# A change to a kernel

A Trainium2 kernel in raw Bass. Each change is traced through the code before it is run; then its result is given, and at the end why.

## The inputs

From the reference program:

~~~python
D_MODEL = 2048
BATCH = 1
SEQ = 256
DEPTH = 1
CHUNK = 64
HEAD_DIM = 64
N_HEADS_SWA = 16
N_KV_SWA = 4
N_HEADS_FOX = 16
WINDOW = 128
WINDOW_CHUNKS = WINDOW // CHUNK
Q_BLOCK = 128
ROPE_THETA = 10000.0
D_FF = 5632
CONV_W = 3
EPS = 1e-5
NEG_INF = -1e30
MIX_WIDTH = (N_HEADS_SWA + N_HEADS_FOX) * HEAD_DIM
SWA_Q = N_HEADS_SWA * HEAD_DIM
SWA_KV = N_KV_SWA * HEAD_DIM
FOX_W = N_HEADS_FOX * HEAD_DIM
IN_SPLITS = (SWA_Q, SWA_KV, SWA_KV, FOX_W, FOX_W, FOX_W, N_HEADS_FOX)
IN_WIDTH = SWA_Q + 2 * SWA_KV + 3 * FOX_W + N_HEADS_FOX
kernel_name = "hymba_swa_sink_fox_convffn"
_drawn_inputs = setup_inputs
def setup_inputs(seed: int = 0) -> dict:
    key = jax.random.key(seed)
    ks = jax.random.split(key, 14)
    f32 = jnp.float32
    x = jax.random.normal(ks[0], (BATCH, SEQ, D_MODEL), f32)
    norm_mix = 1.0 + 0.02 * jax.random.normal(ks[1], (DEPTH, D_MODEL), f32)
    w_in = jax.random.normal(ks[2], (DEPTH, D_MODEL, IN_WIDTH), f32) * D_MODEL ** -0.5
    sinks = 0.5 * jax.random.normal(ks[3], (DEPTH, N_HEADS_SWA), f32)
    b_f = jax.random.uniform(ks[4], (DEPTH, N_HEADS_FOX), f32, 1.0, 5.0)
    w_o = jax.random.normal(ks[5], (DEPTH, MIX_WIDTH, D_MODEL), f32) * MIX_WIDTH ** -0.5
    norm_ffn = 1.0 + 0.02 * jax.random.normal(ks[6], (DEPTH, D_MODEL), f32)
    w_up = jax.random.normal(ks[7], (DEPTH, D_MODEL, 2 * D_FF), f32) * D_MODEL ** -0.5
    conv_w = jax.random.normal(ks[8], (DEPTH, CONV_W, 2 * D_FF), f32) * CONV_W ** -0.5
    conv_b = 0.01 * jax.random.normal(ks[9], (DEPTH, 2 * D_FF), f32)
    w_down = jax.random.normal(ks[10], (DEPTH, D_FF, D_MODEL), f32) * D_FF ** -0.5
    norm_final = 1.0 + 0.02 * jax.random.normal(ks[11], (D_MODEL,), f32)
    return {"x": x, "norm_mix": norm_mix, "w_in": w_in, "sinks": sinks, "b_f": b_f,
            "w_o": w_o, "norm_ffn": norm_ffn, "w_up": w_up, "conv_w": conv_w,
            "conv_b": conv_b, "w_down": w_down, "norm_final": norm_final}
def setup_inputs(seed=0):
    import zlib
    import numpy as np
    out = dict(_drawn_inputs(seed))
    spreads = {}
    factors = {'norm_mix': 5.78, 'sinks': 8.0, 'norm_ffn': 3.85, 'conv_b': 8.0, 'norm_final': 2.909}
    for name, (base, spread) in spreads.items():
        noise = np.random.default_rng([zlib.crc32(name.encode()), seed]).standard_normal(out[name].shape)
        drawn = base * np.exp(spread * noise) if base else spread * noise
        out[name] = __import__('jax').numpy.asarray(drawn.astype(out[name].dtype))
    for name, factor in factors.items():
        out[name] = (out[name] * factor).astype(out[name].dtype)
    return out
~~~

## The kernel

This version passes the check below. Parts that the changes do not touch are left out, as marked.

~~~python
import numpy as np
import concourse.bass as bass
from concourse import mybir
from contextlib import ExitStack
F32 = mybir.dt.float32
R32 = mybir.dt.float32r
ALU = mybir.AluOpType
ACT = mybir.ActivationFunctionType
AX = mybir.AxisListType
P = 128
D = 2048
S = 256
KB = D // P
MT = S // P
HD = 64
# ... lines 16 to 18 left out
FB = F // P
# ... lines 20 to 31 left out
UP_PAIRS = FB // 4
QUAD_STEPS = 8
UP_DVE_STEPS = 10
GROUPS = D // 512
# ... lines 36 to 39 left out
T_WO = T_QUAD + QUADS * QUAD_TILES
PAIRS = KB // 2
T_UP = T_WO + GROUPS * PAIRS
UP_TILES = 8
T_DOWN = T_UP + UP_PAIRS * 2 * UP_TILES
# ... lines 45 to 48 left out
SUMS_AFTER = ((9, 10, 11, 13, 14, 15, 17, 18, 19, 20), (4, 5, 7, 8, 9, 10, 12, 13, 14, 15))
EXTRA = 2
COMBINE = {0: (0,), 1: (1, 2), 2: (3,), 3: (4,)}
A11, A21, A12, A22 = (0, 0), (0, 1), (1, 0), (1, 1)
S2, S4, S3, S1 = range(4)
def down_plan():
    plan = []
    for g in range(2):
        for i, (half, kt) in enumerate((half, kt) for half in range(2) for kt in PLAIN_KT):
            plan.append((g, "plain", half, kt))
            if i in SUMS_AFTER[g]:
                plan += [(g, "sums", part, SUM_KT[SUMS_AFTER[g].index(i)]) for part in range(4)]
    return plan
DOWN = down_plan()
DOWN_END = len(DOWN)
T_END = T_DOWN + DOWN_END
GROUP_END = [max(t for t, d in enumerate(DOWN) if d[0] == g) + 1 for g in range(2)]
SUMS_END = [max(t for t, d in enumerate(DOWN) if d[0] == g and d[1] == "sums") + 1 for g in range(2)]
def sums_index(t):
    return sum(1 for d in DOWN[:t] if d[1] == "sums" and d[2] == 0)
def raw_slot(t):
    return t % RING if t < 4 * RING else (t - 3 * RING) % (RING + EXTRA)
def raw_before(t):
    return [s for s in range(t) if raw_slot(s) == raw_slot(t)]
def slot_loads(t):
    slot = raw_slot(t)
    return (T_DOWN // RING * 16 + (32 if slot % 2 == 0 else 0) if slot < RING else 0) + 16 * (len(raw_before(t)) + 1)
TSUMS = 2 * len(SUM_KT)
TSUM_TURNS = TSUMS // 2
TURN_DMAS = 10
assert TSUMS % 2 == 0
def turn_tile(turn, k):
    first, last = T_WO - 10, T_DOWN - 2
    return first + (turn * TURN_DMAS + k) * (last - first) // (TSUM_TURNS * TURN_DMAS)
WO_ORDER = [(0, 0), (0, 1), (0, 2), (0, 4), (0, 5), (0, 6), (1, 0), (1, 1), (0, 3), (0, 7),
            (1, 2), (1, 4), (1, 5), (1, 6), (1, 3), (1, 7)] + [(n, p) for n in (2, 3) for p in range(PAIRS)]
WO_LAST = [max(s for s, (g, _) in enumerate(WO_ORDER) if g == n) for n in range(GROUPS)]
WO_FIRST = [min(s for s, (g, _) in enumerate(WO_ORDER) if g == n) for n in range(GROUPS)]
BLOCK = 32
SIDE = P // BLOCK
# ... lines 89 to 95 stand in the diff
def squares_of(n, s):
    after = s - WO_LAST[n]
    if not 0 <= after < TURN_TILES:
        return ()
    return range(after * SQUARES_DONE // TURN_TILES, (after + 1) * SQUARES_DONE // TURN_TILES)
NEXT = QUAD_TILES
PE_SCORES = 13
SOFTMAX = 14
DVE_NORM_A = 15
ACT_EXP = {15: 0, NEXT: 1}
DVE_NORM = {NEXT: 0, NEXT + 1: 1}
TURN_A = NEXT + 1
TURN = {NEXT + 2: 0, NEXT + 3: 1}
PE_VALUES = NEXT + 4
EVACUATE = NEXT + 5
JOIN_VALUES = NEXT + 2
BIAS = 10
PARTED = (0, 2)
class Steps:
    def __init__(self, eng, sem):
        self.eng, self.sem, self.base, self.k, self.i, self.per = eng, sem, 0, 0, 0, 0
    def loop(self, i, first, per):
        self.base, self.k = self.base + self.k - first * per, 0
        self.i, self.per = i, per
    def end(self, passes_end):
        assert self.k == self.per, f"steps per pass: {self.k}"
        self.base, self.k, self.i, self.per = self.base + passes_end * self.per, 0, 0, 0
    def done(self, ins):
        ins.then_inc(self.sem, 1)
        self.k += 1
    def wait(self):
        self.eng.wait_ge(self.sem, self.i * self.per + (self.base + self.k))
class Sbuf:
    def __init__(self, nc):
        self.nc, self.cursor = nc, (nc.sbuf_base + 63) // 64 * 64
    def offset(self, remainder):
        self.cursor += (remainder - self.cursor) % 512
    def place(self, name, shape, dt=F32):
        t = self.nc.alloc_sbuf_tensor_at(name, shape, dt, offset=self.cursor)
        self.cursor += (4 * int(np.prod(shape[1:])) + 31) // 32 * 32
        return t
def program(nc, x, norm_mix, w_in, sinks, b_f, w_o, norm_ffn, w_up, conv_w, conv_b, w_down, norm_final,
            ident_c, tri_c, mask_b_c, cos_c, sin_c, out):
    ctx = ExitStack()
    with ctx:
# ... lines 141 to 203 left out
        moved = sb("moved", [P, 4, MT, SIDE, BLOCK])
# ... lines 205 to 231 left out
        tr_ps = ps("tr_ps", [P, 2, 512])
# ... lines 233 to 236 left out
        up_banks = [tr_ps[:, 0:MT], pj[:, 0:MT]]
# ... lines 238 to 245 left out
        hi_done, lo_done, mm_done = sem("hi_done"), sem("lo_done"), sem("mm_done")
# ... lines 247 to 266 left out
        pad_s, moved_s, moved_d, u_s, c0_s, conv_s, silu_s, gated_s, ghi_s, glo_s = (sem(n) for n in (
            "pad_s", "moved_s", "moved_d", "u_s", "c0_s", "conv_s", "silu_s", "gated_s", "ghi_s", "glo_s"))
# ... lines 269 to 293 left out
        rows = flat[:, D:D + 5 * P].rearrange("p (j n) -> p j n", j=5)
# ... lines 295 to 319 left out
        def _(sp):
# ... lines 321 to 330 left out
            for kt in range(4):
                va_slot, ka_slot = 2 * kt % RING, (2 * kt + 1) % RING
                if kt == 0:
                    load_x(0)
                    sp.dma_start(rows[0:KB, 0], norm_mix.rearrange("a (b p) -> (a b) p", p=P)).then_inc(d_nrm, 16)
# ... lines 336 to 357 left out
            with sp.Fori(0, UP_PAIRS) as j:
                for v in range(2):
                    for kt in range(UP_TILES):
                        load(step_of(j, v, UP_TILES, T_UP + kt), kt % RING, wide(raw, kt % RING),
                             wup[kt][:, :, bass.ds(j * 512 + v * F, 512)])
            for t, (g, kind, part, kt) in enumerate(DOWN):
                if t < RING:
                    sp.wait_ge(lo_done, T_DOWN + t - (RING - 1))
                elif raw_before(t):
                    sp.wait_ge(lo_done, T_DOWN + raw_before(t)[-1] + 1)
                else:
                    sp.wait_ge(glo_s, UP_PAIRS)
# ... lines 370 to 391 left out
        def _(pool):
            pool.memset(ones[:], 1.0).then_inc(ones_s, 1)
            pool.wait_ge(d_x[1], 32)
            for j in range(3):
                pool.dma_start(rows[0:2 * FB, 1 + j], conv_w[0, j].rearrange("(b p) -> b p", p=P)).then_inc(d_cnv, 16)
            pool.dma_start(rows[0:2 * FB, 4], conv_b.rearrange("a (b p) -> (a b) p", p=P)).then_inc(d_cnv, 16)
# ... lines 398 to 404 left out
            def one_at_a_time(turn, step, i):
                if 5 * turn + step > 0:
                    pool.wait_ge(t_done[i], 16 * (5 * turn + step))
                pool.wait_ge(mm_done, turn_tile(turn, 2 * step + i))
# ... lines 409 to 463 left out
        def _(act):
            act.dma_start(ident[:], ident_c).then_inc(d_id, 16)
            act.dma_start(rows[KB:2 * KB, 0], norm_ffn.rearrange("a (b p) -> (a b) p", p=P)).then_inc(d_nrm, 16)
            st = Steps(act, act_step)
            def split_hi(t, slot, paired=False):
                act.wait_ge(d_w[slot], (t - slot) * (16 // RING) + (48 if slot % 2 == 0 else 16))
                act.wait_ge(mm_done, t - (RING - 1))
# ... lines 471 to 475 left out
            def split_hi_early(t):
                slot, n = t % RING, SLOT if t % 2 == 0 else TILE
                act.wait_ge(d_w[slot], (t // RING + 1) * (32 if t % 2 == 0 else 16))
                if t >= RING:
                    act.wait_ge(mm_done, t - (RING - 1))
# ... lines 481 to 534 left out
            act.wait_ge(mm_done, T_QUAD - 1)
# ... lines 536 to 544 left out
            act.wait_ge(mm_done, T_QUAD)
# ... lines 546 to 576 left out
            def quad(j, attend):
                for s in range(QUAD_TILES):
                    if s in (8, 12):
                        act.wait_ge(mm_done, j * QUAD_TILES + (T_QUAD + s))
# ... lines 581 to 587 left out
                    if s == 4:
                        act.wait_ge(mm_done, j * QUAD_TILES + (T_QUAD + 4))
# ... lines 590 to 619 left out
                    if s == 15:
                        act.wait_ge(mm_done, j * QUAD_TILES + (T_QUAD + 16))
# ... lines 622 to 639 left out
                attention(s + NEXT, QUADS - 1)
                if s in WO_LAST:
                    y_squares(WO_LAST.index(s))
                if s - TURN_TILES in WO_LAST:
                    y_hi_turned(WO_LAST.index(s - TURN_TILES))
            def root_of_squares(s):
                if s == 1:
                    act.wait_ge(y2_tot, 1)
                    act.activation(root2, tot2, ACT.Sqrt, bias=eps, scale=1.0 / D).then_inc(y2_root, 1)
                if s == 3:
                    act.wait_ge(r2_s, 1)
                    act.dma_start(r2_dram.rearrange("m p -> p m"), r2c, allow_slow_non_contiguous=True).then_inc(r2_out, 16)
                if s == 6:
                    act.wait_ge(r2_out, 16)
                    act.dma_start(r2b[:], r2_dram.rearrange("m p -> (m p)").partition_broadcast(P)).then_inc(d_r2, 16)
            def move_blocks(j, v, first, last, tiles_done):
                act.wait_ge(mm_done, tiles_done)
                if not (isinstance(j, int) and 2 * j + v == 0):
                    act.wait_ge(u_s, step_of(j, v, 2, 0))
                for i in range(first, last):
                    a, b = divmod(i, SIDE)
                    rows = up_banks[v][a * BLOCK:(a + 1) * BLOCK].rearrange("p m (w b i) -> p m w b i", w=4, b=SIDE)[:, :, :, b]
                    ins = act.activation(moved[b * BLOCK:(b + 1) * BLOCK, :, :, a].rearrange("p w m i -> p m w i"), rows, ACT.Copy)
                return ins
            def conv_first(j, v, pair):
                act.wait_ge(u_s, step_of(j, v, 2, pair + 1))
                if pair == 0 and v == 1 and not (isinstance(j, int) and j == 0):
                    act.wait_ge(glo_s, j)
                for w in range(2 * pair, 2 * pair + 2):
                    act.activation(conv_o[:, v, w], ub[:, w, 2:S + 2], ACT.Identity, scale=tap(2, j * 4 + (w + v * FB)),
                                   bias=tap(3, j * 4 + (w + v * FB))).then_inc(c0_s, 1)
            def silu_gate(j):
                act.wait_ge(conv_s, j * 8 + 4)
                gate = conv_o[:, 0].rearrange("p w n -> p (w n)")
                act.activation(gate, gate, ACT.Silu).then_inc(silu_s, 1)
            def gated_hi(j):
                act.wait_ge(gated_s, j + 1)
                act.activation(g_hi[:, bass.ds(j * 4, 4), :].rearrange("p a n -> p (a n)"),
                               conv_o[:, 1].rearrange("p w n -> p (w n)"), ACT.Copy).then_inc(ghi_s, 1)
# ... lines 679 to 688 stand in the diff
                    if v == 1:
                        finish(j, 0, s)
                        if s == 1 and not first:
                            gated_hi(j - 1)
                    elif not first:
                        finish(j - 1, 1, s)
                        if s == 4:
                            silu_gate(j - 1)
                    else:
                        root_of_squares(s)
                        if s + 1 == TURN_TILES:
                            y_hi_turned(GROUPS - 1)
            up_step(0, 0, True)
            up_step(0, 1, True)
            with act.Fori(1, UP_PAIRS) as j:
                up_step(j, 0, False)
                up_step(j, 1, False)
            def squares(n):
                if n > 0:
                    act.wait_ge(zsq_s, n)
                for m in range(MT):
                    act.wait_ge(z_s, 2 * n + (m + 5))
                    ins = act.activation(z_gain[:, m], nat[:, m, n * 512:(n + 1) * 512], ACT.Square,
                                         accum_out=ss3[:, m, n:n + 1])
                ins.then_inc(zsq_s, 1)
            def down_hi(t):
                slot = t % RING
                g, kind, part, kt = DOWN[t]
                c0 = 512 if kind == "sums" and part == 1 else 0
                act.wait_ge(d_w[raw_slot(t)], slot_loads(t))
                act.wait_ge(mm_done, T_DOWN + t - (RING - 1))
                act.activation(hi[:, slot, c0:TILE], down_raw(t)[:, c0:TILE], ACT.Copy).then_inc(hi_done, 1)
            def sums_hi(q):
                act.wait_ge(s_fp, 4 * q + 4)
                act.activation(s_hi[:, q], sums[:, 0:384], ACT.Copy)
                act.activation(g_hi[:, 2 * SUM_KT[q], P:2 * P], sums[:, 384:512], ACT.Copy).then_inc(shi_s, 1)
            last_step = (UP_PAIRS - 1, 1)
            half = SIDE * SIDE // 2
            for t in range(DOWN_END):
# ... lines 728 to 731 left out
                if t < 2:
                    ins = move_blocks(*last_step, t * half // 2, (t + 1) * half // 2, T_DOWN)
                if t == 1:
                    ins.then_inc(moved_s, 1)
                if t == 1:
                    silu_gate(UP_PAIRS - 1)
                if t in (3, 4):
                    conv_first(*last_step, t - 3)
                if t == 7:
                    gated_hi(UP_PAIRS - 1)
                if 0 < t < GROUP_END[0] - SUMS_AHEAD and DOWN[t + SUMS_AHEAD][:3] == (0, "sums", 0):
                    sums_hi(sums_index(t + SUMS_AHEAD))
                for g in range(2):
                    if t == SUMS_END[g]:
                        act.wait_ge(mm_done, T_DOWN + SUMS_END[g])
# ... lines 747 to 768 left out
        def _(dve):
            st = Steps(dve, dve_step)
            def split_lo(t, slot, paired=False):
# ... lines 772 to 777 left out
                n = SLOT if isinstance(t, int) and t < T_QUAD and t % 2 == 0 else TILE
# ... lines 779 to 944 left out
                st.loop(j, 1, QUAD_STEPS)
                quad(j, True)
                st.end(QUADS)
            def make_y(n):
                for m in range(MT):
                    cols = nat[:, m, n * 512:(n + 1) * 512]
                    dve.tensor_tensor(cols, wo_banks[n % 2][m], cols, ALU.add).then_inc(y_s, 1)
            def turn_squares(n, squares):
                dve.wait_ge(y_s, 2 * n + 2)
                for i in squares:
                    a, b = divmod(i, SIDE)
                    rows = nat[a * BLOCK:(a + 1) * BLOCK, :, n * 512:(n + 1) * 512].rearrange(
                        "p m (k b i) -> p m k b i", k=4, b=SIDE)[:, :, :, b]
                    cols = y_turned[n % 2][b * BLOCK:(b + 1) * BLOCK].rearrange(
                        "p k (m a i) -> p m k a i", m=MT, a=SIDE)[:, :, :, a]
                    ins = dve.transpose(cols, rows)
                    if i == SQUARES_DONE - 1:
                        ins.then_inc(yturn_s, 1)
            def y_lo_turned(n):
                for b in range(4):
                    k = 4 * n + b
                    dve.wait_ge(yhi_s, k + 1)
                    dve.scalar_tensor_tensor(act_lo[:, k], y_turned[n % 2][:, b], g2[:, k:k + 1], act_hi[:, k].bitcast(F32),
                                             ALU.mult, ALU.subtract).then_inc(ylo_s, 1)
            for s, (n, pair) in enumerate(WO_ORDER):
                split_lo(T_WO + s + LEAD, (s + LEAD) % RING)
                attention(s + NEXT, QUADS - 1)
                if s in WO_LAST:
                    dve.wait_ge(mm_done, T_WO + s + 1)
                    make_y(n)
                for g in range(GROUPS):
                    if squares_of(g, s):
                        turn_squares(g, squares_of(g, s))
                if s - TURN_TILES in WO_LAST:
                    y_lo_turned(WO_LAST.index(s - TURN_TILES))
            def root_of_squares(s):
                if s == 0:
                    dve.wait_ge(ysq_s, MT * GROUPS)
                    dve.tensor_reduce(tot2, ss2, AX.X, ALU.add).then_inc(y2_tot, 1)
# ... lines 984 to 991 stand in the diff
            def scale_rows():
                st.wait()
                for pair in range(2):
                    rows = ub[:, 2 * pair:2 * pair + 2, 2:S + 2]
                    dve.tensor_tensor(rows, rows, r2b[:].unsqueeze(1).broadcast_to([P, 2, S]), ALU.mult).then_inc(u_s, 1)
            def conv_rest(j, v, pair):
                for w in range(2 * pair, 2 * pair + 2):
                    dve.wait_ge(c0_s, step_of(j, v, 4, w + 1))
                    st.done(dve.scalar_tensor_tensor(conv_o[:, v, w], ub[:, w, 1:S + 1], tap(1, j * 4 + (w + v * FB)),
                                                     conv_o[:, v, w], ALU.mult, ALU.add))
                st.wait()
                for w in range(2 * pair, 2 * pair + 2):
                    dve.scalar_tensor_tensor(conv_o[:, v, w], ub[:, w, 0:S], tap(0, j * 4 + (w + v * FB)),
                                             conv_o[:, v, w], ALU.mult, ALU.add).then_inc(conv_s, 1)
            def gate(j):
                dve.wait_ge(silu_s, j + 1)
                dve.wait_ge(conv_s, j * 8 + 8)
                dve.tensor_tensor(conv_o[:, 1], conv_o[:, 0], conv_o[:, 1], ALU.mult).then_inc(gated_s, 1)
            def gated_lo(j):
                dve.wait_ge(ghi_s, j + 1)
                dve.tensor_tensor(g_lo[:, bass.ds(j * 4, 4), :].rearrange("p a n -> p (a n)"),
                                  conv_o[:, 1].rearrange("p w n -> p (w n)"),
                                  g_hi[:, bass.ds(j * 4, 4), :].rearrange("p a n -> p (a n)").bitcast(F32),
                                  ALU.subtract).then_inc(glo_s, 1)
            def first_tile(s):
                if s == 0:
                    st.done(dve.memset(ub[:, :, 0:2], 0.0))
                if squares_of(GROUPS - 1, WO_TILES + s):
                    turn_squares(GROUPS - 1, squares_of(GROUPS - 1, WO_TILES + s))
                root_of_squares(s)
                if s + 1 == TURN_TILES:
                    y_lo_turned(GROUPS - 1)
                if s == 7:
                    dve.wait_ge(d_r2, 16)
            def up_step(j, v, first):
                p, b = (j, 0) if v == 1 else (j - 1, 1)
# ... lines 1028 to 1035 stand in the diff
                    split_lo(step_of(j, v, UP_TILES, T_UP + s + LEAD), (s + LEAD) % RING)
# ... lines 1037 to 1044 stand in the diff
            up_step(0, 1, True)
            with dve.Fori(1, UP_PAIRS) as j:
                st.loop(j, 1, UP_DVE_STEPS)
                up_step(j, 0, False)
                up_step(j, 1, False)
                st.end(UP_PAIRS)
            def down_lo(t):
                slot = t % RING
                g, kind, part, kt = DOWN[t]
                c0 = 512 if kind == "sums" and part == 1 else 0
                dve.wait_ge(hi_done, T_DOWN + t + 1)
                dve.tensor_tensor(lo[:, slot, c0:TILE], down_raw(t)[:, c0:TILE], hi[:, slot, c0:TILE].bitcast(F32),
                                  ALU.subtract).then_inc(lo_done, 1)
            def add_values(q):
                kt = SUM_KT[q]
                blocks = slice(2 * kt, 2 * kt + 2)
                if q > 0:
                    dve.wait_ge(s_fp, 4 * q)
                dve.wait_ge(glo_s, kt // 2 + 1)
                dve.tensor_tensor(whole[:], g_hi[:, blocks].rearrange("p b n -> p (b n)").bitcast(F32),
                                  g_lo[:, blocks].rearrange("p b n -> p (b n)").bitcast(F32), ALU.add).then_inc(s_fp, 1)
                dve.wait_ge(s_fp, 4 * q + 1)
                if q > 0:
                    dve.wait_ge(slo_s, q)
                dve.tensor_tensor(sums[:, 2 * P:4 * P].rearrange("p (a n) -> p a n", a=2),
                                  whole[:, 0:2 * P].rearrange("p (a n) -> p a n", a=2),
                                  whole[:].rearrange("p (b m n) -> p b m n", b=2, m=2)[:, :, 1], ALU.subtract).then_inc(s_fp, 1)
                dve.wait_ge(s_fp, 4 * q + 2)
                dve.tensor_tensor(sums[:, 0:P], sums[:, 2 * P:3 * P], whole[:, 3 * P:4 * P], ALU.add).then_inc(s_fp, 1)
                dve.wait_ge(s_fp, 4 * q + 3)
                dve.tensor_tensor(sums[:, P:2 * P], whole[:, 2 * P:3 * P], sums[:, 0:P], ALU.subtract).then_inc(s_fp, 1)
            def sums_lo(q):
                dve.wait_ge(shi_s, q + 1)
                dve.tensor_tensor(s_lo[:, q], sums[:, 0:384], s_hi[:, q].bitcast(F32), ALU.subtract)
                dve.tensor_tensor(g_lo[:, 2 * SUM_KT[q], P:2 * P], sums[:, 384:512], g_hi[:, 2 * SUM_KT[q], P:2 * P].bitcast(F32),
                                  ALU.subtract).then_inc(slo_s, 1)
            def combine(g, step):
                whole, sums = wholes[g], sums_of[g]
                c11, c21, c12, c22 = [nat[:, m, (2 * g + n) * 512:(2 * g + n + 1) * 512] for n in range(2) for m in range(2)]
                if step == 0:
                    dve.wait_ge(mm_done, T_DOWN + SUMS_END[g])
                    dve.tensor_tensor(c11, p2, c11, ALU.add).then_inc(comb_s, 1)
                    dve.wait_ge(first_s, g + 1)
                    if g == 0:
                        dve.wait_ge(s_fp, 4 * len(SUM_KT))
                    else:
                        dve.wait_ge(comb_s, 8)
                    dve.tensor_tensor(whole[:], p6, sums[:], ALU.subtract).then_inc(comb_s, 1)
                if step == 1:
                    dve.wait_ge(comb_s, 8 * g + 1)
                    dve.tensor_tensor(c11, c11, sums[:], ALU.add).then_inc(z_s, 1)
                    dve.wait_ge(comb_s, 8 * g + 2)
                    dve.wait_ge(z_s, 4 * g + 5)
                    dve.tensor_tensor(sums[:], whole[:], p7, ALU.subtract).then_inc(comb_s, 1)
                    dve.tensor_tensor(c21, p4, c21, ALU.add).then_inc(comb_s, 1)
                if step == 2:
                    dve.tensor_tensor(c12, c12, whole[:], ALU.add).then_inc(comb_s, 1)
                    dve.wait_ge(comb_s, 8 * g + 4)
                    dve.tensor_tensor(c21, c21, sums[:], ALU.subtract).then_inc(z_s, 1)
                if step == 3:
                    dve.wait_ge(comb_s, 8 * g + 3)
                    dve.tensor_tensor(c22, c22, sums[:], ALU.add).then_inc(comb_s, 1)
                    dve.wait_ge(comb_s, 8 * g + 5)
                    dve.tensor_tensor(c12, p5, c12, ALU.add).then_inc(comb_s, 1)
                if step == 4:
                    dve.wait_ge(comb_s, 8 * g + 6)
                    dve.tensor_tensor(c22, p5, c22, ALU.add).then_inc(comb_s, 1)
            def make_z(n, m):
                cols = nat[:, m, n * 512:(n + 1) * 512]
                dve.tensor_tensor(cols, (p3, p8)[m], cols, ALU.add).then_inc(z_s, 1)
            def gain(n):
                dve.wait_ge(zsq_s, n + 1)
                for m in range(MT):
# ... lines 1118 to 1135 stand in the diff
                    sums_lo(sums_index(t + SUMS_AHEAD - 1))
# ... lines 1137 to 1143 stand in the diff
                    conv_rest(UP_PAIRS - 1, 1, t - 4)
                if t == 6:
                    gate(UP_PAIRS - 1)
                if t == 7:
                    gated_lo(UP_PAIRS - 1)
                for g in range(2):
                    for step in COMBINE.get(t - SUMS_END[g], ()):
                        combine(g, step)
                if t == GROUP_END[0]:
                    dve.wait_ge(mm_done, T_DOWN + GROUP_END[0])
                    dve.wait_ge(comb_s, 8)
                    for m in range(MT):
                        make_z(1, m)
                if t == SUMS_END[1] + 4:
                    dve.wait_ge(d_gf, 16)
                    gain(0)
                if t == SUMS_END[1] + 5:
                    gain(1)
                if t == SUMS_END[1] + 6:
                    gain(2)
                if t == SUMS_END[1] + 7:
                    dve.tensor_reduce(small[:, 26:28], ss3[:, :, 0:3], AX.X, ALU.add).then_inc(z_tot, 1)
                    dve.wait_ge(z_tot, 1)
                    dve.tensor_scalar(part3, small[:, 26:28], 1.0 / D, EPS, ALU.mult, ALU.add).then_inc(part_s, 1)
            dve.wait_ge(comb_s, 16)
            for m in range(MT):
                dve.wait_ge(last_s, m + 1)
                make_z(3, m)
                dve.wait_ge(z_s, 2 * 3 + m + 5)
                st.done(dve.tensor_tensor(z_gain[:, m], nat[:, m, 3 * 512:D], gfin[:, 3 * 512:D], ALU.mult))
                dve.wait_ge(z_root, m + 1)
                dve.reciprocal(r3[:, m:m + 1], root3[:, m:m + 1]).then_inc(z_rms, 1)
                dve.wait_ge(z_rms, m + 4)
                st.wait()
                for c0, c1 in zip(OUT_CUTS[1:3], OUT_CUTS[2:4]):
                    dve.tensor_scalar(nat[:, m, c0:c1], nat[:, m, c0:c1], r3[:, m:m + 1], None, ALU.mult).then_inc(fin_d, 1)
                dve.wait_ge(zsq_s, 4 + m)
                dve.tensor_scalar(nat[:, m, 3 * 512:D], z_gain[:, m], r3[:, m:m + 1], None, ALU.mult).then_inc(fin_d, 1)
        @block.tensor
        def _(pe):
# ... lines 1184 to 1197 left out
            for pr in range(2):
                turn_x_pair(pr)
                if pr == 0:
                    pe.wait_ge(d_nrm, 32)
                    pe.transpose(pj[:, 3, 0:2 * KB], rows[0:2 * KB, 0, :], ident[0:2 * KB, 0:2 * KB]).then_inc(cst_t, 1)
# ... lines 1203 to 1207 left out
            def features(t, slot, pair, kt, first):
                pe.wait_ge(lo_done, t + 1)
                wh, wl = narrow(hi, slot), narrow(lo, slot)
                for c in range(4):
                    k = 4 * kt + c
                    for b in range(2):
                        bank = pj[:, 2 * pair + b]
                        pe.matmul(bank, wh[:, c, b * P:(b + 1) * P], act_both(k),
                                  start=first and c == 0, stop=False, skip_group_check=True)
                        ins = pe.matmul(bank[:, 0:S], wl[:, c, b * P:(b + 1) * P], act_hi[:, k], start=False, stop=True,
                                        skip_group_check=True)
                ins.then_inc(mm_done, 1)
            def tokens(t, slot, kt, first, scores_ready):
                pe.wait_ge(lo_done, t + 1)
                both = side_by_side(slot)
                for c in range(4):
                    for m in range(MT):
                        k, bank, rows = 4 * kt + c, pj[:, 2 + m], slice(m * P, (m + 1) * P)
                        if c == 3 and m == 1 and kt == PE_SCORES % 4:
                            scores_ready()
                        pe.matmul(bank, act_hi[:, k, rows], both[:, c].rearrange("p a n -> p (a n)"),
                                  start=first and c == 0, stop=False, skip_group_check=True)
                        ins = pe.matmul(bank[:, 0:S], act_lo[:, k, rows], both[:, c, 0], start=False, stop=True,
                                        skip_group_check=True)
                ins.then_inc(mm_done, 1)
            def values_and_gates(kt):
# ... lines 1234 to 1248 left out
                ins.then_inc(mm_done, 1)
# ... lines 1250 to 1273 left out
            def scores_a():
                for g, chunks, keys in ((0, (0, 3), (0, 128)), (1, (1, 2), (0, 64))):
                    for p in range(2):
                        for c in range(2):
                            for h in range(2):
                                half, c0 = slice(h * HD, (h + 1) * HD), g * 256 + p * P
                                n = 64 if chunks[c] == 0 else P
                                ins = pe.matmul(sc_ps[c * 64:c * 64 + 64, h, c0:c0 + n],
                                                qa[half, p, chunks[c] * 64:chunks[c] * 64 + 64],
                                                kq[half, keys[c]:keys[c] + n], start=g == 0 and p == 0, stop=True,
                                                skip_group_check=True)
                ins.then_inc(sa_s, 1)
            def scores_fox(p):
                for c0, q0, n in ((0, 0, 128), (128, 128, 256)):
                    for c in range(2):
                        for h in range(2):
                            half = slice(h * HD, (h + 1) * HD)
                            ins = pe.matmul(fox_banks[p][h][c * 64:c * 64 + 64, c0:c0 + n],
                                            qf[half, p, q0 + c * 64:q0 + c * 64 + 64], kf[half, p, 0:n], start=c0 == 0,
# ... lines 1293 to 1330 left out
            def quad(j, attend):
                for s in range(QUAD_TILES):
                    n, kt = divmod(s, 4)
# ... lines 1334 to 1357 left out
                    elif s == 1:
# ... lines 1359 to 1364 left out
                        for m in range(MT):
                            for k in range(m + 1):
                                t0 = 0 if k == m else P
                                for n, part in enumerate((nlf_hi, nlf_lo)):
                                    ins = pe.matmul(tr_ps[:, 0, m * NH:(m + 1) * NH], tri[:, t0:t0 + P], part[:, k],
                                                    start=m == 0 and k == 0 and n == 0, stop=True, skip_group_check=True)
                        ins.then_inc(fcum_ps, 1)
                        pe.wait_ge(d_cnv, 64)
                        for k in range(4):
                            ins = pe.transpose(tr_ps[:, 1, 128 + 88 * k:216 + 88 * k], rows[0:88, 1 + k, :], ident[0:88, 0:88])
                        ins.then_inc(cst_t, 1)
                    if s == PE_SCORES:
                        scores_fox(0)
                        scores_fox(1)
                        scores_a()
            quad(0, False)
            with pe.Fori(1, QUADS) as j:
                quad(j, True)
            for s, (n, pair) in enumerate(WO_ORDER):
                if s == WO_FIRST[0]:
                    pe.wait_ge(expa_s, QUADS)
                if s == WO_FIRST[1]:
                    pe.wait_ge(evac_d, 3 * QUADS + 1)
                    pe.wait_ge(vf_s, QUADS)
                    pe.wait_ge(read_s, 2 * QUADS)
                if s in WO_FIRST[2:]:
                    pe.wait_ge(y_s, 2 * n - 2)
                if (n, pair) == (0, QUADS - 1):
                    pe.wait_ge(mixlo_s, 2 * QUADS - 1)
                if (n, pair) == (0, 2 * QUADS - 1):
                    pe.wait_ge(mixlo_s, 2 * QUADS)
                pe.wait_ge(lo_done, T_WO + s + 1)
                wh, wl = wide(hi, s % RING), wide(lo, s % RING)
                for c in range(2):
                    k = 2 * pair + c
                    for m in range(MT):
                        ins = mm3(wo_banks[n % 2][m], mix_hi[:, k, m * P:(m + 1) * P], mix_lo[:, k, m * P:(m + 1) * P],
                                  wh[:, c], wl[:, c], start=pair == 0 and c == 0)
                ins.then_inc(mm_done, 1)
                attention(s + NEXT, QUADS - 1)
# ... lines 1405 to 1410 stand in the diff
                    if first and v == 0:
                        pe.wait_ge(ylo_s, 2 * s + 2)
                    pe.wait_ge(lo_done, step_of(j, v, UP_TILES, T_UP + s + 1))
                    wh, wl = wide(hi, s % RING), wide(lo, s % RING)
                    for c in range(2):
                        k = 2 * s + c
                        for m in range(MT):
                            ins = mm3(up_banks[v][:, m], act_hi[:, k, m * P:(m + 1) * P], act_lo[:, k, m * P:(m + 1) * P],
                                      wh[:, c], wl[:, c], start=k == 0)
                    ins.then_inc(mm_done, 1)
            up_step(0, 0, True)
            up_step(0, 1, True)
            with pe.Fori(1, UP_PAIRS) as j:
                up_step(j, 0, False)
                up_step(j, 1, False)
            def down_mm(bank, a_hi, a_lo, slot, c, start):
                cols = slice(c * 512, (c + 1) * 512)
                return mm3(bank, a_hi, a_lo, hi[:, slot, cols], lo[:, slot, cols], start=start)
            def down(t, tiles):
                g, kind, half, kt = DOWN[t]
                for c in range(2):
                    for m in tiles:
                        b, cols = 2 * kt + c, slice(m * P, (m + 1) * P)
                        bank = ((p2, p4), (p3, p8))[half][m]
                        first = kt == 0 and c == 0 and (half, m) != (1, 0)
                        ins = down_mm(bank, g_hi[:, b, cols], g_lo[:, b, cols], t % RING, c, first)
                return ins
            def down_sums(t):
                g, kind, part, kt = DOWN[t]
                q, slot = sums_index(t - part) % len(SUM_KT), t % RING
                def g_part(a):
                    b, m = a
                    return g_hi[:, 2 * kt + b, m * P:(m + 1) * P], g_lo[:, 2 * kt + b, m * P:(m + 1) * P]
                def s_part(i):
                    if i == S1:
                        return g_part(A21)
                    return s_hi[:, q, i * P:(i + 1) * P], s_lo[:, q, i * P:(i + 1) * P]
                if part == 0:
                    down_mm(p1, *g_part(A11), slot, 0, q == 0)
                    ins = down_mm(p2, *g_part(A12), slot, 1, False)
                elif part == 1:
                    ins = down_mm(p3, *s_part(S4), slot, 1, q == 0)
                elif part == 2:
                    down_mm(p5, *s_part(S1), slot, 0, q == 0)
                    ins = down_mm(p7, *s_part(S3), slot, 1, q == 0)
                else:
                    down_mm(p4, *g_part(A22), slot, 0, False)
                    ins = down_mm(p6, *s_part(S2), slot, 1, q == 0)
                return ins
            for t in range(DOWN_END - LAST):
                g, kind, part, kt = DOWN[t]
                if g == 0:
                    pe.wait_ge(glo_s, kt // 2 + 1)
                if t == GROUP_END[0]:
                    pe.wait_ge(comb_s, 4)
# ... lines 1466 to 1472 stand in the diff
                if g == 0 and kind == "sums" and part == 1:
                    pe.wait_ge(slo_s, SUM_KT.index(kt) + 1)
                pe.wait_ge(lo_done, T_DOWN + t + 1)
                if kind == "plain":
                    ins = down(t, range(MT))
                else:
                    ins = down_sums(t)
                ins.then_inc(mm_done, 1)
            for m in range(MT):
                for t in range(DOWN_END - LAST, DOWN_END):
                    if m == 0:
                        pe.wait_ge(lo_done, T_DOWN + t + 1)
                    ins = down(t, [m])
                ins.then_inc(last_s, 1)
def constants():
    pos = np.arange(S)
    inv = (1.0 / (np.float32(10000.0) ** (np.arange(HD // 2, dtype=np.float32) * np.float32(2.0 / HD)))).astype(np.float32)
    ang = (pos.astype(np.float32)[None, :] * inv[:, None]).astype(np.float32)
    cos, sin = np.cos(ang).astype(np.float32), np.sin(ang).astype(np.float32)
    tri = np.triu(np.ones((P, P), np.float32))
    q, k = np.arange(P)[:, None], np.arange(S)[None, :]
    def mask(valid):
        both = np.concatenate([valid(q, k[:, :P]), valid(q + P, k)], axis=1)
        return np.where(both, 0.0, -1e30).astype(np.float32)
    return {
        "ident_c": np.eye(P, dtype=np.float32),
        "tri_c": np.concatenate([tri, np.ones((P, P), np.float32)], axis=1),
        "mask_b_c": mask(lambda q, k: k <= q)[:, :P].copy(),
        "cos_c": np.concatenate([cos] * 4),
        "sin_c": np.concatenate([-sin, sin] * 2),
    }
NAMES = ("x", "norm_mix", "w_in", "sinks", "b_f", "w_o", "norm_ffn", "w_up", "conv_w", "conv_b", "w_down", "norm_final")
def kernel(**inputs):
    import concourse.bacc as bacc
    from concourse.bass_utils import run_bass_kernel_spmd
    nc = bacc.Bacc("TRN2", target_bir_lowering=False, num_devices=1)
    arrays = {name: np.ascontiguousarray(inputs[name]) for name in NAMES}
    arrays.update(constants())
    args = [nc.dram_tensor(name, a.shape, mybir.dt.from_np(a.dtype), kind="ExternalInput").ap()
# ... lines 1512 to 1515 left out
~~~

## The check

Each version is built for the chip and then run in the instruction-level simulator with its race detector on. The run must end, and the outputs must be finite and agree with the reference within bounds. A version can fail by a data race, a semaphore race, a deadlock, NaN or inf, wrong values, a read of memory that it has not written, or a refusal by the build. The simulator fills memory that was never written with NaN and refuses most reads of bytes that still belong to an earlier tile.

## Change 1, to the kernel above

~~~diff
--- before.py
+++ after.py
@@ -89,7 +89,9 @@
 TURN_TILES = 5
 SQUARES_DONE = SIDE * SIDE
 WO_TILES = len(WO_ORDER)
-MOVES = {0: (0, 5), 1: (5, 9), 2: (9, 13), 3: (13, SIDE * SIDE)}
+MOVES = {0: (0, 5), 1: (5, 10)}
+DVE_MOVES = {0: (10, 13), 1: (13, SIDE * SIDE)}
+DVE_SHARE = 6
 SUMS_AHEAD = 6
 def step_of(j, v, per, c):
     return j * (2 * per) + (v * per + c)
@@ -679,10 +681,10 @@
             def finish(j, v, s):
                 if s in MOVES:
                     ins = move_blocks(j, v, *MOVES[s], step_of(j, v, UP_TILES, T_UP + UP_TILES))
-                    if MOVES[s][1] == SIDE * SIDE:
+                    if MOVES[s][1] == SIDE * SIDE - DVE_SHARE:
                         ins.then_inc(moved_s, 1)
-                if s in (5, 6):
-                    conv_first(j, v, s - 5)
+                if s in (3, 4):
+                    conv_first(j, v, s - 3)
             def up_step(j, v, first):
                 for s in range(UP_TILES):
                     split_hi(step_of(j, v, UP_TILES, T_UP + s + LEAD), (s + LEAD) % RING)
@@ -984,8 +986,17 @@
                 if s == 2:
                     dve.wait_ge(y2_root, 1)
                     dve.reciprocal(r2c, root2).then_inc(r2_s, 1)
-            def turn_moved(j, v):
+            def move_blocks(j, v, first, last, tiles_done):
+                dve.wait_ge(mm_done, tiles_done)
+                if not (isinstance(j, int) and 2 * j + v == 0):
+                    dve.wait_ge(u_s, step_of(j, v, 2, 0))
+                for i in range(first, last):
+                    a, b = divmod(i, SIDE)
+                    rows = up_banks[v][a * BLOCK:(a + 1) * BLOCK].rearrange("p m (w b i) -> p m w b i", w=4, b=SIDE)[:, :, :, b]
+                    dve.tensor_copy(moved[b * BLOCK:(b + 1) * BLOCK, :, :, a].rearrange("p w m i -> p m w i"), rows).then_inc(moved_d, 1)
+            def turn_moved(j, v, share=DVE_SHARE):
                 dve.wait_ge(moved_s, step_of(j, v, 1, 1))
+                dve.wait_ge(moved_d, step_of(j, v, DVE_SHARE, share))
                 if not (isinstance(j, int) and 2 * j + v == 0):
                     dve.wait_ge(conv_s, step_of(j, v, 4, 0))
                 st.done(dve.transpose(ub[:, :, 2:S + 2], moved[:].rearrange("p w m a i -> p w (m a i)")))
@@ -1028,8 +1039,9 @@
                 start = first and v == 0
                 for s in range(UP_TILES):
                     if not start:
-                        if s == 4:
+                        if s == 2:
                             turn_moved(p, b)
+                        if s == 3:
                             scale_rows()
                         if s == 0 and v == 1 and not first:
                             gate(j - 1)
@@ -1037,8 +1049,10 @@
                     if start:
                         first_tile(s)
                     else:
-                        if s in (6, 7):
-                            conv_rest(p, b, s - 6)
+                        if s in DVE_MOVES:
+                            move_blocks(p, b, *DVE_MOVES[s], step_of(p, b, UP_TILES, T_UP + UP_TILES))
+                        if s in (4, 5):
+                            conv_rest(p, b, s - 4)
                         if s == 1 and v == 1 and not first:
                             gated_lo(j - 1)
             up_step(0, 0, True)
@@ -1118,18 +1132,11 @@
                     ins = dve.tensor_tensor(nat[:, m, n * 512:(n + 1) * 512], nat[:, m, n * 512:(n + 1) * 512],
                                             gfin[:, n * 512:(n + 1) * 512], ALU.mult)
                 ins.then_inc(z_rms, 1)
-            def move_blocks(first, last):
-                for i in range(first, last):
-                    a, b = divmod(i, SIDE)
-                    rows = up_banks[1][a * BLOCK:(a + 1) * BLOCK].rearrange("p m (w b i) -> p m w b i", w=4, b=SIDE)[:, :, :, b]
-                    dve.tensor_copy(moved[b * BLOCK:(b + 1) * BLOCK, :, :, a].rearrange("p w m i -> p m w i"), rows).then_inc(moved_d, 1)
             half = SIDE * SIDE // 2
             dve.wait_ge(mm_done, T_DOWN)
             for t in range(DOWN_END):
                 if t == 2:
-                    dve.wait_ge(moved_d, half)
-                if t == 2:
-                    turn_moved(UP_PAIRS - 1, 1)
+                    turn_moved(UP_PAIRS - 1, 1, half)
                 if t > 0 and t + SUMS_AHEAD < GROUP_END[0] and DOWN[t + SUMS_AHEAD][:3] == (0, "sums", 0):
                     add_values(sums_index(t + SUMS_AHEAD))
                 if t > 0 and t + SUMS_AHEAD - 1 < GROUP_END[0] and DOWN[t + SUMS_AHEAD - 1][:3] == (0, "sums", 0):
@@ -1137,7 +1144,7 @@
                 if t + LEAD < DOWN_END:
                     down_lo(t + LEAD)
                 if t < 2:
-                    move_blocks(half + t * half // 2, half + (t + 1) * half // 2)
+                    move_blocks(UP_PAIRS - 1, 1, half + t * half // 2, half + (t + 1) * half // 2, T_DOWN)
                 if t == 2:
                     scale_rows()
                 if t in (4, 5):
@@ -1405,6 +1412,7 @@
             def up_step(j, v, first):
                 if not first:
                     pe.wait_ge(moved_s, step_of(j, v, 1, -1))
+                    pe.wait_ge(moved_d, step_of(j, v, DVE_SHARE, -DVE_SHARE))
                 elif v == 1:
                     pe.wait_ge(y_s, MT * GROUPS)
                 for s in range(UP_TILES):
@@ -1466,7 +1474,7 @@
                 if DOWN[t][1:3] == ("sums", 0) and kt == SUM_KT[0]:
                     if g == 0:
                         pe.wait_ge(moved_s, 2 * UP_PAIRS)
-                        pe.wait_ge(moved_d, SIDE * SIDE // 2)
+                        pe.wait_ge(moved_d, DVE_SHARE * (2 * UP_PAIRS - 1) + SIDE * SIDE // 2)
                     else:
                         pe.wait_ge(comb_s, 8)
                         pe.wait_ge(z_s, 8)
~~~

### Trace

1. The diff, in order:
 - Constants: ACT `MOVES` becomes blocks 0..4 and 5..9; `DVE_MOVES` takes 10..12 and 13..15; `DVE_SHARE = 6`.
 - ACT `finish`: `moved_s` rises at end index 10; `conv_first` moves from s=5,6 to s=3,4.
 - DVE: a general `move_blocks` (reads `up_banks`, writes `moved`, increments `moved_d`); `turn_moved` gains a `moved_d` wait.
 - DVE `up_step`: turn at s=2, scale at s=3, moves at s=0,1, `conv_rest` at s=4,5.
 - Tail: the local `move_blocks` and its wait go; the general ones are called.
 - PE: `up_step` waits on `moved_d`; the first sums tile waits for a larger `moved_d`.

2. Coverage of `moved`. Each step has 16 blocks, i = 4a+b. ACT does 0..9 and DVE 10..15. `MOVES[1][1]` is 10 = 16-6, so `moved_s` rises once per step, on block 9. In the tail ACT does t=0: 0..3 and t=1: 4..7, with `moved_s` at t=1; DVE does 8..11 and 12..15. No block is missed or done twice. Destinations `moved[b*32.., :, :, a]` differ in b or a, so the two engines write different bytes.

3. `moved_d` counts. Let n = 2j+v; F is 5632, so FB = 44, `UP_PAIRS` = 11 and n runs 0..21. Every step before the tail adds 6.
 - n=0, moved in DVE `up_step(0, 1)`: `turn_moved` waits 6*0+6 = 6. Reached.
 - n=10: waits 66 after eleven steps of 6. Reached.
 - n=21: share = 8, waits 126+8 = 134; 21 steps give 126 and the tail gives 8. Reached exactly.
 - PE sums wait: 6*21+8 = 134. The same.
 Only DVE increments `moved_d`, so each value has one meaning.

4. PE reuse of an up bank. Step n writes the bank of step n-2. It waits `moved_s` >= n-1 and `moved_d` >= 6n-6 = 6(n-1), which means steps 0..n-2 are moved by both engines. For j=1, v=0 that is 1 and 6. At n=21 it is 20 and 120. So no matmul overwrites an unread block. `down` names p2 and p4 before the first sums tile; the placement of p1..p8 is left out, but the new wait there stands beside the old `moved_s` of 22, so ordering is no weaker than the removed share's.

5. Can DVE overwrite `moved` while the previous transpose reads it? The new mover waits `u_s` >= 2n. `scale_rows` raises `u_s` twice per step, and its `st.wait()` follows the transpose. For n=1 the wait is 2, for n=21 it is 42; both come from the scale of step n-1, issued at s=3 of the previous `up_step`. Step 0 needs no wait because no transpose precedes it. ACT holds the same wait. Closed.

6. Does `turn_moved` read finished data? It waits `moved_s` for ACT's share and `moved_d` for its own. The Trainium skill's VectorE page warns that the drain between DVE instructions is not a visibility fence; the explicit `moved_d` wait meets that warning. Overwriting `ub` still waits `conv_s` >= 4n, after both `conv_rest` pairs of the previous step, which themselves waited ACT's `c0_s`.

7. Does the earlier timetable deadlock? DVE at s=0 issues the split for tile LEAD and then waits for the previous step's `mm_done`. PE ends that step with tiles whose lo parts DVE issued earlier, so it can finish. ACT finishes blocks 5..9 at s=1; DVE waits for them at s=2. DVE scales at s=3 before its s=3 split; ACT at s=3 and s=4 waits `u_s` 2n+1 and 2n+2, both raised there. DVE `conv_rest` at s=4 needs `c0_s` from ACT s=3, and at s=5 from ACT s=4. All edges point back in time.

8. Is `conv_o` overwritten too soon by the earlier `conv_first`? For v=0 values, ACT writes `conv_o[:, 0]` at s=3 of `up_step(j, 1)`. The reader `gate(j - 1)` is at DVE s=0, and ACT's `gated_hi(j - 1)` at s=1 waits `gated_s` >= j, so the gate is complete. For v=1 values `conv_first` keeps its `glo_s` wait, which covers the reader `gated_lo`. `silu_gate(j - 1)` at s=4 touches `conv_o[:, 0]` while pair 1 fills `conv_o[:, 1]`. No clash.

9. Step counter. Each `up_step` has one `st.done` in the turn and four in `conv_rest`: 5, and 10 per pass, equal to `UP_DVE_STEPS`. The order is turn, scale, conv as before, and the DVE moves use `moved_d`, not `st`. The assert holds.

10. Operands. DVE `tensor_copy` takes one PSUM input and writes SBUF; the same shapes were used in the old tail. Each copy stays inside 32 partitions. Removing the tail's wait for `moved_d` >= `half` loses nothing, since `turn_moved` now carries 134. `mm_done` >= `T_DOWN` is still waited.

11. PSUM: do ACT and DVE read the same bank and quadrant unordered? Index a selects source partitions 32a. ACT's blocks 8, 9 have a=2, and DVE's 10, 11 also have a=2, in both banks of `up_banks[v]`. The old tail split at 8, so its engines used quadrants 0,1 against 2,3. The skill's PSUM page states that ScalarE and VectorE reads of one bank and quadrant at once raise a collision, reads included. No semaphore orders these four blocks.

12. Follow that in time. DVE takes blocks 10 and 11 first, straight after its s=0 split and the `mm_done` wait. ACT, released by the same `mm_done`, first does blocks 0..4, then the s=1 split, then 5, 6, 7. At the skill's rates a 256-element PSUM copy is about 0.39 µs on DVE and 0.36 µs on ACT, so DVE leaves quadrant 2 after roughly 0.8 µs while ACT arrives after eight copies and a split, nearly 3 µs or more. A late DVE could still meet it. Both sides are reads and no byte changes, so as an ordinary data race it is harmless; only a check that counts unordered reads of a bank would object.

13. Forecast: counts, reuse of banks, of `moved`, `ub` and `conv_o` all close, and no cycle appears. The riskiest new access is DVE's read of quadrant 2 beside ACT's; its lead over ACT keeps the two apart in time, and neither writes. PE's `moved_d` wait closes the new overwrite hazard. A pass is expected, with an unordered bank access as the main remaining doubt.

Verdict before the run: it passes the check (chance of passing: 70 in 100).

### Result

The version failed with a data race.

~~~text
PsumBankConflict: PSUM bank conflict (core 0): Activation READ(tr_ps) and the earlier DVE READ(tr_ps) both use PSUM bank 6, partitions 64-95, and nothing orders them: the earlier instruction is DVE instruction #404 and engine Activation is only synchronized with DVE instructions through #399.
Prior Instruction I-3295 : DVE TensorCopy out=[dt.float32@moved_94_set+98368:[[1024, 32], [128, 2], [256, 4], [1, 32]]] in=[dt.float32@tr_ps_set+65632:[[1024, 32], [128, 8], [1, 32]]]  update:S[moved_d]++1
Current Instruction I-1830 : ACT Activation out=[dt.float32@moved_94_set+64:[[1024, 32], [128, 2], [256, 4], [1, 32]]] in=[dt.float32@tr_ps_set+65536:[[1024, 32], [128, 8], [1, 32]], 0, 1, 0] func=ActivationFunctionType.Copy 
~~~

## Trying a fix

Step 11 found this fault. ACT's I-1830 is block 8 and DVE's I-3295 block 11: both read bank 6, partitions 64-95. The change's split at block 10 cuts a=2. The repair must split at block 8, between quadrants, as the tail does.

~~~diff
--- before.py
+++ after.py
@@ -90,7 +90,7 @@
 SQUARES_DONE = SIDE * SIDE
 WO_TILES = len(WO_ORDER)
-MOVES = {0: (0, 5), 1: (5, 10)}
-DVE_MOVES = {0: (10, 13), 1: (13, SIDE * SIDE)}
-DVE_SHARE = 6
+MOVES = {0: (0, 4), 1: (4, 8)}
+DVE_MOVES = {0: (8, 12), 1: (12, SIDE * SIDE)}
+DVE_SHARE = 8
 SUMS_AHEAD = 6
 def step_of(j, v, per, c):
~~~

ACT now reads only partitions 0-63 and DVE only 64-127, so no bank and quadrant is shared by the two. Every moved_d count follows DVE_SHARE: 8 per step, 168 before the tail, 176 at its end, and moved_s still rises at index 16-8=8. The main risk is a second fault in the earlier turn, scale or convolution timetable that the first message hid; the printed waits close those, so a pass is likely. Chance of passing: 87 in 100.

The patched version passed the check.

The run confirms that the patched version passes the check; it was not run on a chip. The patch cures the fault: each quadrant of `up_banks[v]` has one mover, with no wait added. It gives up the 10 to 6 division for 8 to 8. "The repair must split at block 8" is too strict: a cut at block 4 or 12, or a semaphore that orders the two engines' reads of the shared quadrant, would also meet the rule. "Every moved_d count follows DVE_SHARE" is false: the tail's last 8 come from `half` and `SIDE * SIDE // 2`.

## Why change 1 failed

The rule that decides the case is on the Trainium skill's PSUM page: two engines on one bank and 32-partition quadrant must be ordered, reads against reads included.

Before the change ACT moved all sixteen blocks of every step but the last, and the last was cut at `half`, a quadrant boundary.

Results on a chip could be harmed: the page measures wrong data and status 1004 when such reads overlap. Whether these reads overlap in time on a chip was not tested.

The trace in hindsight. Step 11 found the pair: "No semaphore orders these four blocks." Step 12 then closed it with "as an ordinary data race it is harmless; only a check that counts unordered reads of a bank would object", and step 13 forecast a pass. That contradicts the page cited in step 11, on which colliding reads return wrong data.

The closing argument was an estimated lead of DVE over ACT. A lead is not an order: no wait in either `move_blocks` holds one engine behind the other's copies of the same step. The estimate also left out `gate(j - 1)`, which DVE runs before its split and moves at s=0 when v is 1 inside the loop.

The old tail's split, which step 11 itself compared, showed a cut on a quadrant boundary; 10 is not a multiple of `SIDE`. The counts of steps 2 to 5 hold on recount for the division at 10; the patched version changes those that use `DVE_SHARE`.

To carry over. When a change shares the evacuation of one PSUM tile between ScalarE and VectorE, check that the cut falls on a 32-partition boundary or between banks, or that a semaphore orders the two engines; estimated timing and read-only access do not close the conflict.
